# A change to a kernel

A Trainium2 kernel in raw Bass. Each change is traced through the code before it is run; then its result is given, and at the end why.

## The inputs

From the reference program:

~~~python
D_MODEL = 1024
BATCH = 1
SEQ = 4096
DEPTH = 1
DEC_BATCH = 8
DEC_SEQ = 8
PAST_LEN = 1024
PAGE_SIZE = 128
HEAD_DIM = 64
ROT_DIM = HEAD_DIM // 4
ROPE_THETA = 500000.0
EPS = 1e-6
A_HEADS = 6
A_KV_HEADS = 2
DILATED_PATTERNS = ((128, 1), (512, 4), (2048, 16))
WIN_MAX = max(w for w, _ in DILATED_PATTERNS)
B_HEADS = 6
B_KV_HEADS = 2
IDX_HEADS = 8
IDX_DIM = 64
TOPK_MAX = 256
Q_BLOCK = 128
C_HEADS = 4
MEM_LEN = 256
A_Q = A_HEADS * HEAD_DIM
A_KV = A_KV_HEADS * HEAD_DIM
B_Q = B_HEADS * HEAD_DIM
B_KV = B_KV_HEADS * HEAD_DIM
C_Q = C_HEADS * HEAD_DIM
MIX_WIDTH = A_Q + B_Q + C_Q
SPLIT_SIZES = (A_Q, A_KV, A_KV, A_Q, B_Q, B_KV, B_KV, IDX_HEADS * IDX_DIM, IDX_DIM, IDX_HEADS, B_Q, C_Q, C_Q)
SPLIT_POINTS = tuple(int(v) for v in np.cumsum(SPLIT_SIZES)[:-1])
IN_WIDTH = sum(SPLIT_SIZES)
kernel_name = 'hymba_dilated_dsa_memory_step'
_drawn_inputs = setup_inputs
def setup_inputs(seed: int = 0) -> dict:
    key = jax.random.key(seed)
    ks = jax.random.split(key, 20)
    f32 = jnp.float32
    n_pages = PAST_LEN // PAGE_SIZE
    n_phys = (DEC_BATCH * n_pages * 5) // 4
    lw = min(WIN_MAX, PAST_LEN)
    nrm = lambda k, shape, scale=1.0: jax.random.normal(k, shape, f32) * scale
    page_table = jax.random.permutation(ks[10], n_phys)[: DEC_BATCH * n_pages].reshape(DEC_BATCH, n_pages).astype(jnp.int32)
    return {
        'x_prompt': nrm(ks[0], (BATCH, SEQ, D_MODEL)),
        'x_sample': nrm(ks[1], (DEC_BATCH, DEC_SEQ, D_MODEL)),
        'mem_prompt': nrm(ks[2], (BATCH, MEM_LEN, D_MODEL)),
        'cache_win_k': nrm(ks[3], (DEPTH, DEC_BATCH, lw, A_KV_HEADS, HEAD_DIM)),
        'cache_win_v': nrm(ks[4], (DEPTH, DEC_BATCH, lw, A_KV_HEADS, HEAD_DIM)),
        'cache_dsa_k': nrm(ks[5], (DEPTH, n_phys, PAGE_SIZE, B_KV_HEADS, HEAD_DIM)),
        'cache_dsa_v': nrm(ks[6], (DEPTH, n_phys, PAGE_SIZE, B_KV_HEADS, HEAD_DIM)),
        'cache_idx_k': nrm(ks[7], (DEPTH, n_phys, PAGE_SIZE, IDX_DIM)),
        'cache_mem_k': nrm(ks[8], (DEPTH, DEC_BATCH, MEM_LEN, C_HEADS, HEAD_DIM)),
        'cache_mem_v': nrm(ks[9], (DEPTH, DEC_BATCH, MEM_LEN, C_HEADS, HEAD_DIM)),
        'page_table': page_table,
        'g_in': 1.0 + nrm(ks[11], (DEPTH, D_MODEL), 0.01),
        'w_in': nrm(ks[12], (DEPTH, D_MODEL, IN_WIDTH), D_MODEL ** -0.5),
        'w_out': nrm(ks[13], (DEPTH, MIX_WIDTH, D_MODEL), MIX_WIDTH ** -0.5),
        'g_mem': 1.0 + nrm(ks[14], (DEPTH, D_MODEL), 0.01),
        'w_mem_kv': nrm(ks[15], (DEPTH, D_MODEL, 2 * C_Q), D_MODEL ** -0.5),
        'g_final': 1.0 + nrm(ks[16], (D_MODEL,), 0.01),
    }
def setup_inputs(seed=0):
    import zlib
    import numpy as np
    out = dict(_drawn_inputs(seed))
    spreads = {}
    factors = {'g_in': 5.516, 'g_mem': 5.765, 'g_final': 5.715}
    for name, (base, spread) in spreads.items():
        noise = np.random.default_rng([zlib.crc32(name.encode()), seed]).standard_normal(out[name].shape)
        drawn = base * np.exp(spread * noise) if base else spread * noise
        out[name] = __import__('jax').numpy.asarray(drawn.astype(out[name].dtype))
    for name, factor in factors.items():
        out[name] = (out[name] * factor).astype(out[name].dtype)
    return out
~~~

## The kernel

This version passes the check below. Parts that the changes do not touch are left out, as marked.

~~~python
from contextlib import ExitStack
import numpy as np
import concourse.bass as bass
from concourse import mybir
F32 = mybir.dt.float32
BF16 = mybir.dt.bfloat16
U16 = mybir.dt.uint16
I32 = mybir.dt.int32
ALU = mybir.AluOpType
ACT = mybir.ActivationFunctionType
AX = mybir.AxisListType
P = 128
# ... lines 13 to 19 left out
PAGE = 128
# ... lines 21 to 24 left out
TOPK = 256
# ... lines 26 to 39 left out
def project_memory(nc, ins, outs, scr):
    with ExitStack() as ctx:
        def sb(name, shape, dt=F32):
            return ctx.enter_context(nc.sbuf_tensor("m_" + name, shape, dt))
        def sem(name):
            return ctx.enter_context(nc.semaphore("m_" + name))
# ... lines 46 to 78 left out
        def _(act):
            act.wait_ge(loaded, 64)
            for t in range(2):
                act.activation(junk[:, t, :], x[:, t, :], ACT.Square, accum_out=ssq[:, t:t + 1]).then_inc(squared, 1)
# ... lines 83 to 89 left out
        def _(dve):
            dve.wait_ge(loaded, 64)
            for k in range(KD):
                dve.tensor_scalar(w[:, k, :], w[:, k, :], g[:, k:k + 1], None, ALU.mult).then_inc(w_scaled, 1)
            dve.wait_ge(squared, 2)
            dve.tensor_scalar(ms[:, :], ssq[:, :], 1.0 / D, EPS, ALU.mult, ALU.add).then_inc(mean_done, 1)
# ... lines 96 to 123 left out
def project_tokens(nc, ins, outs, scr):
    NLAST = NT // 2
    with ExitStack() as ctx:
        def sb(name, shape, dt=F32):
            return ctx.enter_context(nc.sbuf_tensor("t_" + name, shape, dt))
        def sem(name):
            return ctx.enter_context(nc.semaphore("t_" + name))
# ... lines 131 to 159 left out
        def heads(p, a, n, b=None):
# ... lines 161 to 165 left out
        def _(sp):
# ... lines 167 to 190 left out
            def step(u, p, t, ahead):
# ... lines 192 to 204 left out
            step(0, 0, 0, 2)
            step(0, 1, 1, 3)
            with sp.Fori(1, NLAST - 1) as u:
                step(u, 0, 2 * u, 2 * u + 2)
                step(u, 1, 2 * u + 1, 2 * u + 3)
            u = NLAST - 1
            step(u, 0, 2 * u, "sample")
            step(u, 1, 2 * u + 1, None)
# ... lines 213 to 218 left out
        def _(act):
            def square(u, p):
                act.wait_ge(x_in[p], 16 * (u + 1))
                act.activation(junk[:, :], x[:, p, :], ACT.Square, accum_out=ssq[:, p:p + 1]).then_inc(squared, 1)
# ... lines 223 to 251 left out
            def step(u, p, start=False, prev=None, ahead=None):
# ... lines 253 to 264 left out
            step(0, 0, start=True, ahead=(0, 1))
            step(0, 1, start=True, prev=(0, 0), ahead=(1, 0))
            with act.Fori(1, NLAST) as u:
                step(u, 0, prev=(u - 1, 1), ahead=(u, 1))
                step(u, 1, prev=(u, 0), ahead=(u + 1, 0))
            step(NLAST, 0, prev=(NLAST - 1, 1))
# ... lines 271 to 273 left out
        def _(dve):
            def mean(u, p):
                dve.wait_ge(squared, 2 * u + p + 1)
                dve.tensor_scalar(ms[:, p:p + 1], ssq[:, p:p + 1], 1.0 / D, EPS, ALU.mult, ALU.add)\
# ... lines 278 to 287 left out
            def rotate(u, p, t):
# ... lines 289 to 292 left out
                for pair, part in ((True, 0), (False, 16)):
                    n = 16 if pair else 9
                    v = heads(p, AQ, 8, BQ) if pair else heads(p, IQ, 9)
                    ta, tb = turned_a[:, part:part + n, :], turned_b[:, part:part + n, :]
# ... lines 297 to 305 left out
                    dve.tensor_tensor(ta, v, trig(0, 16), ALU.mult)
                    dve.tensor_tensor(cut(tb, 0, 8), cut(v, 8, 16), trig(16, 24), ALU.mult)
                    last = dve.tensor_tensor(cut(tb, 8, 16), cut(v, 0, 8), trig(24, 32), ALU.mult)
                    last.then_inc(rope_step, 1)
                dve.wait_ge(rope_step, 2 * (2 * u + p + 1))
                dve.tensor_tensor(heads(p, AQ, 8, BQ), turned_a[:, 0:16, :].rearrange("q (s h) d -> q s h d", s=2),
                                  turned_b[:, 0:16, :].rearrange("q (s h) d -> q s h d", s=2), ALU.add)
                dve.tensor_tensor(heads(p, IQ, 9), turned_a[:, 16:25, :], turned_b[:, 16:25, :], ALU.add)
                dve.tensor_scalar(z[:, p, IW:IW + 8], z[:, p, IW:IW + 8], IDX_SCALE, None, ALU.mult)\
# ... lines 315 to 323 left out
            def gates(u, p):
                dve.wait_ge(exp_done, 3 * (2 * u + p + 1))
                dve.tensor_scalar(sig[:, :], sig[:, :], 1.0, None, ALU.add).then_inc(gate_step, 1)
# ... lines 327 to 329 left out
                for s, (a, n) in zip((0, 384, 768), ((AG, 384), (BG, 384), (CG, 256))):
                    last = dve.tensor_tensor(z[:, p, a:a + n], z[:, p, a:a + n], sig[:, s:s + n], ALU.mult)
                last.then_inc(gated, 1)
            def step(prev=None, prev_t=None, ahead=None, start=False, x_start=False):
# ... lines 334 to 349 left out
            for k in range(KD):
                dve.tensor_scalar(w[:, k, :], w[:, k, :], g[:, k:k + 1], None, ALU.mult).then_inc(w_scaled, 1)
            step(ahead=(0, 1), x_start=True)
            step(prev=(0, 0), prev_t=0, ahead=(1, 0), start=True)
            step(prev=(0, 1), prev_t=1, ahead=(1, 1), start=True)
            with dve.Fori(1, NLAST - 1) as u:
                step(prev=(u, 0), prev_t=2 * u, ahead=(u + 1, 0))
                step(prev=(u, 1), prev_t=2 * u + 1, ahead=(u + 1, 1))
            u = NLAST - 1
            step(prev=(u, 0), prev_t=2 * u, ahead=(u + 1, 0))
            step(prev=(u, 1), prev_t=2 * u + 1)
            step(prev=(NLAST, 0), prev_t=NT)
# ... lines 362 to 366 left out
                    if k % 4 == 0 and not start:
                        pe.wait_ge(xT_ready, 2 * (2 * u + p) + k // 4 - 1)
                    mm = pe.transpose(xp[k // 4][:, k % 4, :], x[:, p, k * P:(k + 1) * P], ident[:, :])
                    if k % 4 == 3:
                        mm.then_inc(x_turned, 1)
            def turn_z(u, p, start=False):
                pe.wait_ge(roped, 2 * u + p + 1)
                pe.wait_ge(pairs_packed, 4 * (2 * u + p + 1))
                cols = [z[:, p, IQ + P * i:IQ + P * (i + 1)] for i in range(4)]
                cols += [packed[:, p, i, :] for i in range(6)]
                cols += [z[:, p, CQ + P * i:CQ + P * (i + 1)] for i in range(2)]
                cols += [z[:, p, AK:AK + P], z[:, p, BK:BK + P], packed[:, p, 6, :]]
                for i, c in enumerate(cols):
                    if i % 4 == 0 and not (start and i < 8):
                        pe.wait_ge(qT_ready, 4 * (2 * u + p) + i // 4 - 1)
                    mm = pe.transpose(tp[i // 4 % 2][:, i % 4, :], c, ident[:, :])
                    if i % 4 == 3 or i == T_N - 1:
                        mm.then_inc(z_turned, 1)
            def tile(u, p, prev=None, ahead=None, start=False, prev_start=False):
                pe.wait_ge(xT_ready, 2 * (2 * u + p) + 2)
                for c, (a, n) in enumerate(ZCHUNKS):
                    if c == 2 and prev:
                        turn_z(*prev, start=prev_start)
                    if c == 5 and ahead:
                        turn_x(*ahead)
                    if not (start and c < 2):
                        pe.wait_ge(z_out, NZ * (2 * u + p) + c - 1)
                    for k in range(KD):
                        mm = pe.matmul(zp[(NZ * p + c) % 2][:, 0:n], xT[:, p, k, :], w[:, k, a:a + n],
                                       start=(k == 0), stop=(k == KD - 1))
                    mm.then_inc(z_ready, 1)
            pe.wait_ge(const_in, 48)
            turn_x(0, 0, start=True)
            pe.wait_ge(w_scaled, KD)
            tile(0, 0, ahead=(0, 1), start=True)
            tile(0, 1, prev=(0, 0), ahead=(1, 0), prev_start=True)
            with pe.Fori(1, NLAST) as u:
                tile(u, 0, prev=(u - 1, 1), ahead=(u, 1))
                tile(u, 1, prev=(u, 0), ahead=(u + 1, 0))
            tile(NLAST, 0, prev=(NLAST - 1, 1))
            turn_z(NLAST, 0)
class Tally:
    def __init__(self, sem, credit, per, tiles):
        self.sem, self.credit, self.per = sem, credit, per
        self.base = [credit + sum(p * n for p, n in zip(per[:g], tiles[:g])) for g in range(len(per))]
    def at(self, g, j, k):
        if isinstance(j, int):
            return self.base[g] + j * self.per[g] + k
        return j * self.per[g] + (self.base[g] + k)
class Attend:
    def __init__(self, kind, head, chunks):
        self.kind, self.head, self.chunks = kind, head, chunks
        if kind == "C":
            self.slot, self.half, self.out = T_CQ + head // 2, head % 2, (12 + head) * HD
        else:
            self.slot, self.half = (T_AQ if kind == "A" else T_BQ) + head % 3, head // 3
            self.out = (head if kind == "A" else 6 + head) * HD
def spans(lo, hi):
    return [(c, min(512, hi - c)) for c in range(lo, hi, 512)]
class Group:
    def __init__(self, tiles, idx, b_chunks, a_chunks, kinds):
        self.tiles, self.idx = tiles, idx
        self.width = sum(w for _, w in idx)
        order = (0, 3, 1, 4, 2, 5)
        self.heads = []
        if "B" in kinds:
            self.heads += [Attend("B", h, b_chunks) for h in order]
        self.n_b = len(self.heads)
        a_heads = [Attend("A", h, a_chunks) for h in order] if "A" in kinds else []
        c_heads = [Attend("C", h, [(0, MEM)]) for h in range(4)] if "C" in kinds else []
        while a_heads or c_heads:
            self.heads += a_heads[:1] + c_heads[:1]
            a_heads, c_heads = a_heads[1:], c_heads[1:]
        self.n_idx = 8 * len(idx)
        self.first = [0]
        for a in self.heads:
            self.first.append(self.first[-1] + len(a.chunks))
        self.n_att = self.first[-1]
# ... lines 445 to 455 stand in the diff
    WB = max([sum(w for _, w in a.chunks) for g in groups for a in g.heads if a.kind == "B"] + [W])
    SW = max(sum(w for _, w in a.chunks) for g in groups for a in g.heads)
    topk = any(a.kind == "B" for g in groups for a in g.heads)
    lastw = io["causal_width"]
    ptw = R if nseq == 1 else nseq * (R // nseq * (nseq + 1))
    with ExitStack() as ctx:
        def sb(name, shape, dt=F32):
            return ctx.enter_context(nc.sbuf_tensor(f"{tag}_{name}", shape, dt))
        def tally(name, credit, per):
            return Tally(ctx.enter_context(nc.semaphore(f"{tag}_{name}")), credit, [per(g) for g in groups], tiles)
        io["open"](ctx, sb)
        ident, q_sb = io["ident"], io["q"]
        S = sb("S", [R, 2, SW])
        PT = sb("PT", [P, 2, 4, ptw])
        o_sb = sb("o", [R, D])
        mc = sb("mc", [R, 2, 8])
        mjunk = sb("mjunk", [R, 2, 8])
        negm = sb("negm", [R, 2])
        lsum = sb("lsum", [R, 2])
        linv = sb("linv", [R, 2])
        zero_bias = sb("zero_bias", [R, MEM])
        if topk:
            X = sb("X", [R, W])
            relu = sb("relu", [R, 4, 512])
            Y = sb("Y", [R, W])
            GE = Y[:, :].bitcast(BF16)[:, 0:W]
            GT = Y[:, :].bitcast(BF16)[:, W:2 * W]
# ... lines 483 to 488 stand in the diff
            top8 = sb("top8", [R, 8])
            pick = sb("pick", [R, 8])
        SC = [ctx.enter_context(nc.psum_tensor(f"{tag}_SC{i}", [P, 512], F32)) for i in range(4)]
        TP = [ctx.enter_context(nc.psum_tensor(f"{tag}_TP{i}", [P, 4, R], F32)) for i in range(2)]
        OP = [ctx.enter_context(nc.psum_tensor(f"{tag}_OP{i}", [P, 512], F32)) for i in range(2)]
        n_heads = lambda g: len(g.heads)
        n_att = lambda g: g.n_att
        s_ready = tally("s_ready", 1, lambda g: g.s_all)
        relu_ready = tally("relu_ready", 1, lambda g: g.n_idx)
        idx_added = tally("idx_added", 4, lambda g: g.n_idx)
        s_biased = tally("s_biased", 1, n_att)
        max_ready = tally("max_ready", 1, n_heads)
        exp_done = tally("exp_done", 1, n_heads)
        p_turned = tally("p_turned", 1, n_att)
        pT_ready = tally("pT_ready", 2, n_att)
        pv_done = tally("pv_done", 2, n_att)
        inv_ready = tally("inv_ready", 1, n_heads)
        o_out = tally("o_out", 2, n_heads)
        step = tally("step", 1, lambda g: LINKS if g.idx else 0)
        q_in = tally("q_in", 16, lambda g: 32 if g.idx else 0)
        ac_in = tally("ac_in", 16, lambda g: 64 if g.n_att > g.first[g.n_b] else 0)
        b_in = tally("b_in", 16, lambda g: 32 if g.n_b else 0)
        bias_in = tally("bias_in", 16, lambda g: 16 if g.n_a else 0)
        causal_in = tally("causal_in", 16, lambda g: 16 if g.idx else 0)
        iw_in = tally("iw_in", 16, lambda g: 16 if g.idx else 0)
        o_stored = tally("o_stored", 16, lambda g: 32 if g.n_att > g.first[g.n_b] else 0)
        ob_stored = tally("ob_stored", 16, lambda g: 16 if g.n_b else 0)
        const_in = ctx.enter_context(nc.semaphore(f"{tag}_const_in"))
        keys_in = [ctx.enter_context(nc.semaphore(f"{tag}_keys_in{g}")) for g in range(len(groups) // 2 if io["n_keys"] else 0)]
        set_up = ctx.enter_context(nc.semaphore(f"{tag}_set_up"))
        passed = ctx.enter_context(nc.semaphore(f"{tag}_passed"))
        copied = ctx.enter_context(nc.semaphore(f"{tag}_copied"))
        sems = dict(s_ready=s_ready, s_biased=s_biased, idx_added=idx_added, step=step, q_in=q_in, ac_in=ac_in,
                    b_in=b_in, bias_in=bias_in, causal_in=causal_in, iw_in=iw_in, o_stored=o_stored, ob_stored=ob_stored, o_out=o_out,
                    const_in=const_in, keys_in=keys_in, copied=copied, passed=passed, set_up=set_up)
        block = ctx.enter_context(nc.Block())
        def wait(eng, t, g, j, k):
            eng.wait_ge(t.sem, t.at(g, j, k))
        def index_items(G):
            return [(2 * h2 + half, c0, w) for h2 in range(4) for c0, w in G.idx for half in range(2)]
        def over_tiles(eng, g, body):
            if groups[g].tiles == 1:
                body(g, 0)
# ... lines 532 to 537 stand in the diff
                      inv_ready, o_out, step, q_in, ac_in, b_in, bias_in, causal_in, iw_in, o_stored, ob_stored):
                pool.sem_inc(t.sem, t.credit)
            pool.memset(zero_bias[:, :], 0.0).then_inc(set_up, 1)
            if nseq > 1:
                pool.memset(PT[:, :, :, :], 0.0).then_inc(set_up, 1)
            else:
                pool.memset(q_sb[:, :, :], 0.0).then_inc(set_up, 1)
        @block.sync
        def _(sp):
            if topk:
                sp.dma_start(pow2[:, :], io["pow2"][0:R, :]).then_inc(const_in, 16)
                sp.dma_start(ranks[:, :], io["ranks"][0:R, :]).then_inc(const_in, 16)
            else:
                sp.sem_inc(const_in, 32)
            io["sync"](sp, sems, o_sb)
        @block.tensor
        def _(pe):
            def bank_free(g, j, n):
                G = groups[g]
                m = n - 4
                if m < 0:
                    wait(pe, s_biased, g, j, 0)
                    if not groups[g - 1].heads:
                        wait(pe, relu_ready, g, j, 0)
                elif m < G.n_idx:
                    wait(pe, relu_ready, g, j, m + 1)
                else:
                    wait(pe, s_biased, g, j, m - G.n_idx + 1)
            def scores(kind, slot, half, c0, w, bank):
                for n in range(nseq):
                    mm = pe.matmul(bank[0:R, 0:w], io["query"](kind, slot, half, n), io["key"](kind, slot, half, n, c0, w),
                                   start=(n == 0), stop=(n == nseq - 1))
                mm.then_inc(s_ready.sem, 1)
            def head_scores(g, j, a):
                G = groups[g]
                A = G.heads[a]
                if a == G.n_b:
                    wait(pe, ac_in, g, j, 64)
                if a == 0 and G.n_b:
                    wait(pe, b_in, g, j, 32)
                for i, (c0, w) in enumerate(A.chunks):
                    n = G.n_idx + G.first[a] + i
                    bank_free(g, j, n)
                    scores(A.kind, A.slot, A.half, c0, w, SC[n % 4])
            def values(g, j, a, i):
                G = groups[g]
                A = G.heads[a]
                n = G.first[a] + i
                c0, w = A.chunks[i]
                if i == 0:
                    wait(pe, o_out, g, j, a - 1)
                wait(pe, pT_ready, g, j, n + 1)
                last_chunk = i == len(A.chunks) - 1
                for b in range(w // P):
                    for q in range(nseq):
                        lhs = PT[:, n % 2, b, q * R:(q + 1) * R] if nseq > 1 else PT[:, n % 2, b, :]
                        mm = pe.matmul(OP[a % 2][0:R, 0:HD], lhs, io["value"](A, q, c0 // P + b),
                                       start=(i == 0 and b == 0 and q == 0),
                                       stop=(last_chunk and b == w // P - 1 and q == nseq - 1))
                mm.then_inc(pv_done.sem, 1)
            def head_values(g, j, a):
# ... lines 599 to 604 stand in the diff
                    s0 = c0 - A.chunks[0][0]
                    for b in range(w // P):
                        mm = pe.transpose(TP[n % 2][:, b, :], S[:, a % 2, s0 + b * P:s0 + (b + 1) * P],
                                          ident[0:R, 0:R])
                    mm.then_inc(p_turned.sem, 1)
# ... lines 610 to 615 stand in the diff
                    wait(pe, q_in, g, j, 32)
                    for n, (h, c0, w) in enumerate(index_items(G)):
                        bank_free(g, j, n)
# ... lines 619 to 628 stand in the diff
                if io["n_keys"] and g % 2 == 0 and g < len(groups) - 1:
                    pe.wait_ge(keys_in[g // 2], io["n_keys"])
                over_tiles(pe, g, tile)
        @block.scalar
        def _(act):
            def head(g, j, a):
                G = groups[g]
                A = G.heads[a]
                n_cols = sum(w for _, w in A.chunks)
                wait(act, max_ready, g, j, a + 1)
                act.activation(S[:, a % 2, 0:n_cols], S[:, a % 2, 0:n_cols], ACT.Exp, bias=negm[:, a % 2:a % 2 + 1],
                               accum_out=lsum[:, a % 2:a % 2 + 1]).then_inc(exp_done.sem, 1)
                for i, (c0, w) in enumerate(A.chunks):
                    n = G.first[a] + i
                    wait(act, pv_done, g, j, n - 1)
                    wait(act, p_turned, g, j, n + 1)
                    nb = w // P
                    if nseq == 1:
                        src, dst = TP[n % 2][:, 0:nb, :], PT[:, n % 2, 0:nb, :]
                    else:
                        src = TP[n % 2][:, 0:nb, :].rearrange("p b (n t) -> p b n t", n=nseq)
                        dst = PT[:, n % 2, 0:nb, :].rearrange("p b (n x) -> p b n x", n=nseq)[:, :, :, 0:R // nseq]
                    act.activation(dst, src, ACT.Copy).then_inc(pT_ready.sem, 1)
            def out(g, j, a):
                A = groups[g].heads[a]
                if a == 0 and groups[g].n_b:
                    wait(act, ob_stored, g, j, 0)
                if a == groups[g].n_b:
                    wait(act, o_stored, g, j, 0)
                wait(act, pv_done, g, j, groups[g].first[a + 1])
                wait(act, inv_ready, g, j, a + 1)
                act.activation(o_sb[:, A.out:A.out + HD], OP[a % 2][0:R, 0:HD], ACT.Copy,
                               scale=linv[:, a % 2:a % 2 + 1]).then_inc(o_out.sem, 1)
            def tile(g, j):
                G = groups[g]
                for n, (h, c0, w) in enumerate(index_items(G)):
                    wait(act, idx_added, g, j, n - 3)
                    wait(act, s_ready, g, j, n + 1)
                    act.activation(relu[:, n % 4, 0:w], SC[n % 4][0:R, 0:w], ACT.Relu).then_inc(relu_ready.sem, 1)
                for a in range(len(G.heads)):
                    head(g, j, a)
                    if a:
                        out(g, j, a - 1)
                if G.heads:
                    out(g, j, len(G.heads) - 1)
            for g in range(len(groups)):
                over_tiles(act, g, tile)
        @block.vector
# ... lines 677 to 683 stand in the diff
                base = A.chunks[0][0]
                if a == G.n_b:
                    wait(dve, bias_in, g, j, 16)
                for i, (c0, w) in enumerate(A.chunks):
                    n = G.first[a] + i
                    if i == 0:
                        wait(dve, p_turned, g, j, G.first[a - 1] if a >= 2 else 0)
                    wait(dve, s_ready, g, j, G.n_idx + n + 1)
                    dve.sem_inc(passed, 1)
                    bias = {"A": io["biasA"], "B": biasB if topk else None, "C": zero_bias}[A.kind]
                    dve.tensor_tensor_reduce(S[:, a % 2, c0 - base:c0 - base + w], SC[(G.n_idx + n) % 4][0:R, 0:w],
                                             bias[:, c0 - base:c0 - base + w], SCALE, FAR, ALU.add, ALU.max,
                                             mc[:, a % 2, i:i + 1]).then_inc(s_biased.sem, 1)
                wait(dve, s_biased, g, j, G.first[a + 1])
                k = len(A.chunks)
                dve.tensor_scalar(mjunk[:, a % 2, 0:k], mc[:, a % 2, 0:k], -1.0, None, ALU.mult, ALU.min,
                                  accum_out=negm[:, a % 2:a % 2 + 1]).then_inc(max_ready.sem, 1)
            def inverse(g, j, a):
                wait(dve, exp_done, g, j, a + 1)
                if a >= 2:
                    wait(dve, o_out, g, j, a - 1)
                else:
                    wait(dve, o_out, g, j, 0)
                dve.reciprocal(linv[:, a % 2:a % 2 + 1], lsum[:, a % 2:a % 2 + 1]).then_inc(inv_ready.sem, 1)
            def tile(g, j):
                G = groups[g]
                nb, L = len(G.idx), G.width
                lk = [0]
                def link(ins):
                    lk[0] += 1
                    ins.then_inc(step.sem, 1)
                    wait(dve, step, g, j, lk[0])
                def index_scores():
                    wait(dve, iw_in, g, j, 16)
                    last = {}
                    for n, (h, c0, w) in enumerate(index_items(G)):
                        x, r = X[:, c0:c0 + w], relu[:, n % 4, 0:w]
                        wait(dve, relu_ready, g, j, n + 1)
                        if c0 not in last:
                            dve.tensor_scalar(x, r, io["iw"][:, 0:1], None, ALU.mult).then_inc(idx_added.sem, 1)
                        else:
                            wait(dve, idx_added, g, j, last[c0] + 1)
                            dve.scalar_tensor_tensor(x, r, io["iw"][:, h:h + 1], x, ALU.mult, ALU.add)\
                                .then_inc(idx_added.sem, 1)
                        last[c0] = n
                    wait(dve, idx_added, g, j, G.n_idx)
                def bracket():
                    link(dve.tensor_reduce(c(RMIN), X[:, 0:L], AX.X, ALU.min))
                    wait(dve, causal_in, g, j, 16)
                    link(dve.tensor_tensor(X[:, L - lastw:L], X[:, L - lastw:L], io["causal"], ALU.add))
                    link(dve.tensor_reduce(c(RMAX), X[:, 0:L], AX.X, ALU.max))
                    link(dve.tensor_tensor(c(RANGE), c(RMAX), c(RMIN), ALU.subtract))
# ... lines 736 to 742 stand in the diff
                        link(dve.tensor_scalar(GE[:, 0:L], X[:, 0:L], c(MID), None, ALU.is_ge, ALU.add,
                                               accum_out=c(CNT)))
# ... lines 745 to 762 stand in the diff
                    link(dve.tensor_tensor(c(KTH), c(KTH), c(FEW), ALU.mult))
                    dve.scalar_tensor_tensor(c(CUT), c(HI), c(MANY), c(KTH), ALU.mult, ALU.add)
                    link(dve.scalar_tensor_tensor(c(FLOOR), c(LO), c(MANY), c(KTH), ALU.mult, ALU.add))
                def rank_equals():
                    dve.tensor_scalar(GT[:, 0:L], X[:, 0:L], c(CUT), None, ALU.is_gt, ALU.add, accum_out=c(C2))
                    link(dve.tensor_scalar(GE[:, 0:L], X[:, 0:L], c(FLOOR), None, ALU.is_ge))
                    link(dve.tensor_scalar(c(REST), c(C2), -1.0, float(TOPK), ALU.mult, ALU.add))
                    link(dve.tensor_tensor_scan(rank[:, 0:L], GE[:, 0:L], GT[:, 0:L], 0.0, ALU.add, ALU.subtract))
                def make_bias():
                    link(dve.scalar_tensor_tensor(biasB[:, 0:L], rank[:, 0:L], c(REST), GT[:, 0:L],
                                                  ALU.is_le, ALU.max))
                    link(dve.tensor_tensor(biasB[:, 0:L], biasB[:, 0:L], GE[:, 0:L], ALU.mult))
                    link(dve.tensor_scalar(biasB[:, 0:L], biasB[:, 0:L], 1.0, -NEG, ALU.subtract, ALU.mult))
                    link(dve.tensor_tensor(biasB[:, L - lastw:L], biasB[:, L - lastw:L], io["causal"], ALU.add))
                    assert lk[0] == LINKS, lk
                if nb:
# ... lines 779 to 798 stand in the diff
            dve.wait_ge(set_up, 2)
            for g in range(len(groups)):
                over_tiles(dve, g, tile)
def attend_prompt(nc, ins, outs, scr):
    NG, TG = NT // 4, 4
    upto = lambda g: spans(0, 512 * (g + 1))
    window = lambda g: spans(512 * max(0, g - 4), 512 * (g + 1))
    groups = []
    for g in range(NG):
        groups.append(Group(1, upto(g), upto(g - 1), window(g), "ABC" if g else "AC"))
        groups.append(Group(TG - 1, upto(g), upto(g), window(g), "ABC"))
    groups.append(Group(1, [], upto(NG - 1), [], "B"))
    t = {}
    S0 = WINDOW + 3 * P
    def opened(ctx, sb):
        for name, shape in (("akT", [P, SEQ]), ("bkT", [P, SEQ]), ("ikT", [P, SEQ]), ("av", [P, NT, P]),
                            ("bv", [P, NT, P]), ("ckT", [P, 2, MEM]), ("cv", [P, 2, MEM]), ("ident", [P, P]),
                            ("q", [P, 24, P]), ("iw", [P, 8]), ("biasA", [P, 5 * 512]), ("causal", [P, 512])):
            t[name] = sb(name, shape)
        io.update(ident=t["ident"], q=t["q"], biasA=t["biasA"], causal=t["causal"][:, :], iw=t["iw"])
    def key(kind, slot, half, n, c0, w):
        if kind == "C":
            return t["ckT"][:, slot - T_CQ, c0:c0 + w]
        return t[{"I": "ikT", "A": "akT", "B": "bkT"}[kind]][:, c0:c0 + w]
    def value(A, n, blk):
        if A.kind == "C":
            return t["cv"][:, blk, A.head * HD:(A.head + 1) * HD]
        return t["av" if A.kind == "A" else "bv"][:, blk, A.half * HD:(A.half + 1) * HD]
    def sync(sp, sems, o_sb):
        qkT = scr["qkT"]
        def load(which, g, j):
            rows = bass.ts(TG * g + j, P)
            def queries(lo, hi, sem):
                for half in range(2):
                    sp.dma_start(t["q"][HD * half:HD * half + HD, 2 * lo + half:2 * hi:2, :],
                                 qkT[bass.ds((TG * g + j) * P + HD * half, HD), lo * P:hi * P]
                                 .rearrange("p (s c) -> p s c", c=P)).then_inc(sems[sem].sem, 16)
            if which == "q":
                queries(T_IQ, T_AQ, "q_in")
            elif which == "iw":
                sp.dma_start(t["iw"][:, :], scr["iw"][rows, :]).then_inc(sems["iw_in"].sem, 16)
            elif which == "b":
                queries(T_BQ, T_CQ, "b_in")
            elif which == "ac":
                queries(T_AQ, T_BQ, "ac_in")
                queries(T_CQ, T_AK, "ac_in")
            elif which == "bias":
                n = 512 * min(g + 1, 5)
                off = S0 - (512 * min(g, 4) + j * P)
                sp.dma_start(t["biasA"][:, 0:n], ins["window"][:, bass.ds(off, n)]).then_inc(sems["bias_in"].sem, 16)
            elif which == "causal":
                sp.dma_start(t["causal"][:, :], ins["causal"][bass.ts(j, P), :]).then_inc(sems["causal_in"].sem, 16)
        def wait(name, g, j, k):
            sp.wait_ge(sems[name].sem, sems[name].at(g, j, k))
        def tile(s, j, four, jt, nxt):
            G = groups[s]
            if nxt:
                wait("s_ready", s, j, G.n_idx)
                load("q", *nxt)
                wait("idx_added", s, j, G.n_idx)
                load("iw", *nxt)
            if G.idx:
                if G.n_b:
                    wait("s_ready", s, j, G.s_b)
                load("b", four, jt)
            if G.n_b:
                wait("o_out", s, j, G.n_b)
                sp.dma_start(scr["o"][bass.ts(TG * four + jt - 1, P), 384:768], o_sb[:, 384:768])\
                    .then_inc(sems["ob_stored"].sem, 16)
            if nxt:
                wait("s_biased", s, j, G.n_a)
                sp.sem_inc(sems["passed"], 1)
                load("bias", *nxt)
                wait("s_ready", s, j, G.s_all)
                load("ac", *nxt)
            if G.idx:
                wait("o_out", s, j, len(G.heads))
                for a, b in ((0, 384), (768, 1024)):
                    sp.dma_start(scr["o"][bass.ts(TG * four + jt, P), a:b], o_sb[:, a:b])\
                        .then_inc(sems["o_stored"].sem, 16)
            if nxt:
                wait("step", s, j, LINKS)
# ... lines 881 to 915 left out
def attend_sampled(nc, ins, outs, scr, tag, kinds):
    R, KEYS = NDEC, PAST + P
# ... lines 918 to 922 left out
    with ExitStack() as ctx:
        def sb(name, shape, dt=F32):
            return ctx.enter_context(nc.sbuf_tensor(f"{tag}k_{name}", shape, dt))
        def sem(name):
            return ctx.enter_context(nc.semaphore(f"{tag}k_{name}"))
# ... lines 928 to 950 left out
        with ExitStack() as inner:
            nat = inner.enter_context(nc.sbuf_tensor(f"{tag}k_nat", [P, PAGES, P], F32))
            nat2 = inner.enter_context(nc.sbuf_tensor(f"{tag}k_nat2", [P, PAGES, P], F32))
            table = inner.enter_context(nc.sbuf_tensor(f"{tag}k_table", [1, NSEQ * PAGES], I32))
            NBANK = 4 if paged else 3
            tr = [inner.enter_context(nc.psum_tensor(f"{tag}k_tr{i}", [P, 512], F32)) for i in range(NBANK)]
            passed, cleared, once_in, table_in, loaded, turned, kT_ready, masked = (
                sem(n) for n in ("passed", "cleared", "once_in", "table_in", "loaded", "turned", "kT_ready", "masked"))
# ... lines 959 to 966 left out
            def _(sp):
# ... lines 968 to 982 left out
                def sequence(n, start):
                    if not start:
                        sp.wait_ge(turned, NBANK * n)
                        sp.sem_inc(passed, 1)
                    if paged:
                        for b in range(PAGES):
                            page = sp.value_load(table[0:1, bass.ds(n * PAGES + b, 1)], min_val=0,
                                                 max_val=ins["cache_idx_k"].shape[0] // PAGE - 1)
# ... lines 991 to 1016 left out
            def _(pe):
                def sequence(n, start):
                    pe.wait_ge(loaded, LOADS * (n + 1))
                    for i in range(4 * NBANK):
# ... lines 1021 to 1024 left out
                        elif paged:
# ... lines 1026 to 1047 left out
        def sync(sp, sems, o_sb):
            for name in ("q_in", "b_in") if paged else ("ac_in",):
                sp.sem_inc(sems[name].sem, 64)
# ... lines 1051 to 1056 left out
            sp.wait_ge(sems["o_out"].sem, sems["o_out"].at(last, 0, len(groups[last].heads)))
# ... lines 1058 to 1062 left out
        io.update(key=key, value=value, sync=sync)
        attend(nc, tag, R, NSEQ, groups, io)
def project_out(nc, ins, outs, scr):
    NLAST = NT // 2
    with ExitStack() as ctx:
        def sb(name, shape, dt=F32):
            return ctx.enter_context(nc.sbuf_tensor("f_" + name, shape, dt))
        def sem(name):
            return ctx.enter_context(nc.semaphore("f_" + name))
# ... lines 1072 to 1131 left out
        def _(dve):
            def mix(u, p, start):
                dve.wait_ge(t_in[p], 48 * (u + 1))
                dve.tensor_tensor(o[:, p, :], o[:, p, :], gate[:, p, :], ALU.mult).then_inc(mixed, 1)
# ... lines 1136 to 1140 left out
            def residual(u, p, start):
                for i in range(2):
# ... lines 1143 to 1145 left out
                    dve.tensor_tensor(h[:, p, i * 512:(i + 1) * 512], zp[2 * p + i][:, :],
                                      x[:, p, i * 512:(i + 1) * 512], ALU.add).then_inc(h_ready, 1)
                dve.wait_ge(squared, 2 * u + p + 1)
                dve.tensor_scalar(ms[:, p:p + 1], ssq[:, p:p + 1], 1.0 / D, EPS, ALU.mult, ALU.add)\
# ... lines 1150 to 1153 left out
                dve.tensor_tensor(y[:, p, :], y[:, p, :], gf[:, :], ALU.mult).then_inc(y_ready, 1)
# ... lines 1155 to 1167 left out
        def _(act):
            def norm(u, p, start):
                act.wait_ge(h_ready, 4 * u + 2 * p + 2)
                act.activation(junk[:, :], h[:, p, :], ACT.Square, accum_out=ssq[:, p:p + 1]).then_inc(squared, 1)
# ... lines 1172 to 1212 left out
def shape_tables():
# ... lines 1214 to 1229 left out
    pow2 = np.tile(2.0 ** -np.arange(ROUNDS + 1), (P, 1)).astype(f)
# ... lines 1231 to 1249 left out
def kernel(**inputs):
# ... lines 1251 to 1266 left out
    for name, a in given.items():
        a = _np.ascontiguousarray(a)
        arrays[f"in_{name}"] = a
        ins[name] = nc.dram_tensor(f"in_{name}", a.shape, _mybir.dt.from_np(a.dtype), kind="ExternalInput").ap()
# ... lines 1271 to 1278 left out
~~~

## The check

Each version is built for the chip and then run in the instruction-level simulator with its race detector on. The run must end, and the outputs must be finite and agree with the reference within bounds. A version can fail by a data race, a semaphore race, a deadlock, NaN or inf, wrong values, a read of memory that it has not written, or a refusal by the build. The simulator fills memory that was never written with NaN and refuses most reads of bytes that still belong to an earlier tile. The race detector takes semaphore waits and drains, with what follows from them, as order. Queue order serves between TensorE's matmuls and transposes, except in the row-tile case below; on another engine it does not order a compute instruction's write after an earlier compute instruction's read, whatever the distance. It also counts as data races, when nothing orders them, two engines on one PSUM bank and 32-partition quadrant, reads included; two matmuls from different row tiles of one tiling mode into one bank and quadrant; and two Pool instructions in which different Q7 cores both read or both write the same 16 partitions, the cores being counted from each operand's start partition. A wait on an engine's compute instruction covers its earlier compute instructions. Most reads of SBUF or PSUM bytes last written under another tensor's name are refused, padding included.

## Change 1, to the kernel above

~~~diff
--- before.py
+++ after.py
@@ -445,11 +445,14 @@
         self.s_all = self.n_idx + self.n_att
         self.n_a = max([self.first[i + 1] for i, a in enumerate(self.heads) if a.kind == "A"], default=0)
         self.s_b = self.n_idx + self.first[self.n_b]
+        self.tail = max(self.n_b, len(self.heads) - 5)
     def part(self, a, lo, hi, n):
         at = lambda k: n * (self.first[k] - self.first[lo]) // (self.first[hi] - self.first[lo])
         return (at(a), at(a + 1)) if lo <= a < hi else (0, 0)
-ROUNDS = 24
-LINKS = 6 + 3 * ROUNDS + 17
+FEW_ROUNDS, ROUNDS = 12, 24
+ASKED = 6 + 3 * FEW_ROUNDS + 4
+MORE = 1 + 3 * (ROUNDS - FEW_ROUNDS) + 4
+LINKS = ASKED + 2 + MORE + 14
 def attend(nc, tag, R, nseq, groups, io):
     tiles = [g.tiles for g in groups]
     W = max([g.width for g in groups] + [512])
@@ -483,6 +486,7 @@
             rank = sb("rank", [R, W], U16)
             biasB = sb("biasB", [R, WB], BF16)
             col = sb("col", [R, 24])
+            undone = sb("undone", [1, 1], I32)
             wtab = sb("wtab", [R, ROUNDS + 1])
             pow2 = sb("pow2", [R, ROUNDS + 1])
             ranks = sb("ranks", [R, 8])
@@ -532,6 +536,7 @@
             else:
                 with eng.Fori(0, groups[g].tiles) as j:
                     body(g, j)
+        RMIN, RMAX, RANGE, MID, MARGIN, CNT, STEP, HI, LO, KTH, RK, FEW, MANY, T1, CUT, C2, REST, FLOOR = range(18)
         @block.gpsimd
         def _(pool):
             for t in (s_ready, relu_ready, idx_added, s_biased, max_ready, exp_done, p_turned, pT_ready, pv_done,
@@ -599,6 +604,9 @@
                 G = groups[g]
                 A = G.heads[a]
                 wait(pe, exp_done, g, j, a + 1)
+                if G.idx and a == G.tail + 1:
+                    wait(pe, step, g, j, ASKED + 2)
+                    pe.sem_inc(passed, 1)
                 for i, (c0, w) in enumerate(A.chunks):
                     n = G.first[a] + i
                     wait(pe, pT_ready, g, j, n - 1)
@@ -610,6 +618,10 @@
                     if i:
                         values(g, j, a, i - 1)
                 values(g, j, a, len(A.chunks) - 1)
+            def count_undone(g, j):
+                wait(pe, step, g, j, ASKED)
+                pe.matmul(TP[0][0:1, 0, 0:1], col[:, MANY:MANY + 1], col[:, MANY:MANY + 1], start=True, stop=True)\
+                    .then_inc(step.sem, 1)
             def tile(g, j):
                 G = groups[g]
                 if G.n_idx:
@@ -619,10 +631,14 @@
                         scores("I", T_IQ + h // 2, h % 2, c0, w, SC[n % 4])
                 if G.heads:
                     head_scores(g, j, 0)
+                elif G.idx:
+                    count_undone(g, j)
                 for a in range(len(G.heads)):
                     if a + 1 < len(G.heads):
                         head_scores(g, j, a + 1)
                     head_values(g, j, a)
+                    if G.idx and a == G.tail:
+                        count_undone(g, j)
             pe.wait_ge(const_in, io["n_const"])
             pe.wait_ge(set_up, io["n_set_up"])
             for g in range(len(groups)):
@@ -677,7 +693,6 @@
         def _(dve):
             def c(i):
                 return col[:, i:i + 1]
-            RMIN, RMAX, RANGE, MID, MARGIN, CNT, STEP, HI, LO, KTH, RK, FEW, MANY, T1, CUT, C2, REST, FLOOR, BIG = range(19)
             def head(g, j, a):
                 G = groups[g]
                 A = G.heads[a]
@@ -736,7 +751,9 @@
                     dve.tensor_scalar(wtab[:, :], pow2[:, :], c(RANGE), None, ALU.mult)
                     dve.scalar_tensor_tensor(c(T1), c(RMIN), -1.0, c(RMAX), ALU.mult, ALU.max)
                     link(dve.scalar_tensor_tensor(c(MID), c(RANGE), 0.5, c(RMIN), ALU.mult, ALU.add))
-                    link(dve.scalar_tensor_tensor(c(MARGIN), c(T1), 2.0 ** -21, wtab[:, ROUNDS:ROUNDS + 1],
+                    margin(FEW_ROUNDS)
+                def margin(n):
+                    link(dve.scalar_tensor_tensor(c(MARGIN), c(T1), 2.0 ** -21, wtab[:, n:n + 1],
                                                   ALU.mult, ALU.add))
                 def rounds(k0, k1):
                     for k in range(k0, k1):
@@ -745,18 +762,34 @@
                         link(dve.tensor_scalar(c(STEP), c(CNT), float(TOPK), 0.5, ALU.is_ge, ALU.subtract))
                         link(dve.scalar_tensor_tensor(c(MID), c(STEP), wtab[:, k + 1:k + 2], c(MID),
                                                       ALU.mult, ALU.add))
-                def find_value():
+                def count_above():
                     dve.tensor_tensor(c(HI), c(MID), c(MARGIN), ALU.add)
                     link(dve.tensor_tensor(c(LO), c(MID), c(MARGIN), ALU.subtract))
+                    link(dve.tensor_scalar(GT[:, 0:L], X[:, 0:L], c(HI), None, ALU.is_gt, ALU.add, accum_out=c(CNT)))
+                    link(dve.tensor_scalar(c(RK), c(CNT), -1.0, float(TOPK), ALU.mult, ALU.add))
+                    link(dve.tensor_scalar(c(MANY), c(RK), 8.0, None, ALU.is_gt))
+                def go_on():
+                    assert lk[0] == ASKED, lk
+                    lk[0] += 1
+                    wait(dve, step, g, j, lk[0])
+                    dve.sem_inc(passed, 1)
+                    link(dve.tensor_copy(undone[:, :], TP[0][0:1, 0, 0:1]))
+                    dve.sem_inc(passed, 1)
+                    more = dve.value_load(undone[0:1, 0:1], min_val=0, max_val=R)
+                    with dve.If(more > 0):
+                        margin(ROUNDS)
+                        rounds(FEW_ROUNDS, ROUNDS)
+                        count_above()
+                        dve.sem_inc(passed, 1)
+                    with dve.Else():
+                        dve.sem_inc(step.sem, MORE)
+                    wait(dve, step, g, j, lk[0])
+                def find_value():
                     link(dve.tensor_scalar(Y[:, 0:L], X[:, 0:L], c(HI), FAR, ALU.is_gt, ALU.mult))
                     link(dve.tensor_tensor(Y[:, 0:L], Y[:, 0:L], X[:, 0:L], ALU.add))
                     dve.sem_inc(passed, 1)
                     link(dve.max(top8[:, :], Y[:, 0:L]))
-                def find_rank():
-                    link(dve.tensor_scalar(GT[:, 0:L], X[:, 0:L], c(HI), None, ALU.is_gt, ALU.add, accum_out=c(CNT)))
-                    link(dve.tensor_scalar(c(RK), c(CNT), -1.0, float(TOPK), ALU.mult, ALU.add))
                     dve.tensor_scalar(c(FEW), c(RK), 8.0, None, ALU.is_le)
-                    dve.tensor_scalar(c(MANY), c(RK), 8.0, None, ALU.is_gt)
                     link(dve.tensor_scalar(pick[:, :], ranks[:, :], c(RK), None, ALU.is_equal))
                     link(dve.tensor_tensor_reduce(pick[:, :], pick[:, :], top8[:, :], 1.0, 0.0, ALU.mult, ALU.add,
                                                   c(KTH)))
@@ -779,20 +812,20 @@
                     index_scores()
                     bracket()
                 n_heads = len(G.heads)
-                tail = 0 if n_heads == 0 else max(G.n_b, n_heads - 4)
-                ends = (find_value, find_rank, rank_equals, make_bias)
+                tail = G.tail
+                ends = (count_above, go_on, find_value, rank_equals, make_bias)
                 for a in range(n_heads):
                     head(g, j, a)
                     if a:
                         inverse(g, j, a - 1)
                     if nb and a < tail:
-                        rounds(*G.part(a, 0, tail, ROUNDS))
+                        rounds(*G.part(a, 0, tail, FEW_ROUNDS))
                     elif nb:
                         ends[a - tail]()
                 if n_heads:
                     inverse(g, j, n_heads - 1)
                 elif nb:
-                    rounds(0, ROUNDS)
+                    rounds(0, FEW_ROUNDS)
                     for end in ends:
                         end()
             dve.wait_ge(const_in, io["n_const"])
~~~

### Trace

1. The hunks in order.
- H1: adds `self.tail = max(self.n_b, len(self.heads) - 5)`.
- H1, constants: `FEW_ROUNDS` 12, `ROUNDS` 24, `ASKED` = 6+36+4 = 46, `MORE` = 1+36+4 = 41, `LINKS` = 46+2+41+14 = 103. These set the per-tile count of `step`.
- H2: new SBUF tensor `undone` [1,1] I32.
- H3 and H7: the column names move to the outer scope and `BIG` is dropped.
- H4: in PE `head_values`, at `a == G.tail + 1`, a wait on `step` at `ASKED + 2`.
- H5: PE `count_undone` waits `step` at `ASKED`, multiplies `col[:, MANY]` by itself into `TP[0][0:1, 0, 0:1]`, and increments `step`.
- H6: it is called after `head_values(tail)`, or at once in a group with an index and no heads.
- H8: `bracket` ends in `margin(FEW_ROUNDS)`.
- H9: new `count_above` and `go_on` (reads `TP[0]`, writes `undone`, `If`/`Else`); `find_rank` is merged into `find_value`.
- H10: five ends, 12 rounds spread over heads 0 to `tail`-1.

2. Link count up to `go_on`. `bracket` has RMIN, causal, RMAX, RANGE, MID and margin: 6. Twelve rounds give 36. `count_above` links LO, GT, RK, MANY: 4. The total is 46 and meets `assert lk[0] == ASKED`. The PE increment makes 47 and the copy 48. Tracing the `If` body adds 1+36+4, giving 89. `find_value` links Y, Y, top8, pick, reduce, then lines left out, then KTH and FLOOR. The old count 17 was 4 (value) + rank + 3 + 4, so rank had 6: GT, RK, pick, reduce, KTH, FLOOR. The new rest is 3+4+3+4 = 14, total 103, equal to `LINKS`.

3. Ends per group. "ABC" groups have 16 heads, `n_b` 6, so tail = 11 and ends fall on heads 11 to 15. Group 0 ("AC") has 10 heads, tail 5, ends on 5 to 9. The last group has no index, so `nb` is 0 and PE skips the new calls. All five indices of `ends` are in range. The groups of `attend_sampled` are left out.

4. Can PE and DVE wait on each other? With tail = 11, PE issues `head_scores(12)`, `head_values(11)`, then `count_undone`, which waits for 46. DVE runs `head(11)`, `inverse(10)`, `count_above`; these need scores of head 11, `exp_done` of head 10 and `o_out` of head 8, all issued without 46. DVE then runs `head(12)`: scores 12 are issued ahead of PE's wait for 46, and `p_turned` at `first[11]` is met. `inverse(11)` needs `o_out` at 10, head 9's output, which ACT gives after `head(10)`. Then `go_on` waits 47, given by the PE matmul. PE goes on to `head_scores(13)`, whose `bank_free` may wait on chunks of head 12 (issued by DVE before `go_on`). For a 5-chunk A head, chunk 4 of a head waits on chunk 0 of the same head.

5. That last case, tested. The order after the six B heads is A,C,A,C,A,C,A,C,A,A, so heads 6,8,10,12,14,15 are A and 13 is C with one chunk. `head_scores(13)` waits only on a chunk of head 12. PE then waits 48, which `go_on` gives. `head_scores(14)` comes after that and its fifth chunk needs DVE `head(14)`, which needs `p_turned` of head 12, issued earlier. Head 12's fifth chunk is issued before `head_values(11)` and needs DVE `head(12)` chunk 0, which needs `p_turned` at `first[11]` only; DVE reaches it after `count_above`, which asks nothing of PE. No cycle forms.

6. The write into `TP[0]` against ACT's copies. ACT reads `TP[n % 2]` and increments `pT_ready`. `head_values(11)` ends with `values(.., last)`, which holds `wait(pe, pT_ready, g, j, n + 1)` for the last chunk, and ACT's earlier copies are covered by it. So every ACT read of both `TP` banks is complete before `count_undone`. `start=True` clears bits only in the `TP[0]` bank, which holds no accumulation; `OP` lies in other tensors.

7. DVE's read of `TP[0]`. It follows `wait(dve, step, .., 47)`, so the matmul is complete. The next PE transposes are in `head_values(12)`, behind `wait(pe, step, g, j, ASKED + 2)`, the copy's increment. ACT's next read follows `p_turned` of those transposes. The Trainium skill, "PSUM — Partial Sum Buffer", forbids two engines on one bank and quadrant; these waits keep the three apart. In a headless indexed group, if the sampled code has one, the next transposes belong to a later group, whose lines are left out; its B heads need DVE `head` after `make_bias`, which would order them.

8. `col[:, MANY]`. DVE writes it at link 46, PE reads after waiting 46. The `If` body rewrites it after the wait for 47, so after PE's read. The next tile's write follows in DVE order after the same wait. Operands are fp32 SBUF [R,1], output [1,1] in PSUM; the sum of 0/1 squares is a count up to R.

9. `undone`. The copy converts fp32 to I32, and `link` waits 48 before `value_load`. The following `sem_inc(passed)` and the load are sequencer work. The next tile's write comes after many waits. The range 0..R holds.

10. Semaphore values across the branch. In the `If` arm increments run 49 to 89, each waited. In the `Else` arm `dve.sem_inc(step.sem, MORE)` jumps 48 to 89. Is a wait open to two increments? PE waits for 48. The link increment reaches 48, and DVE waited for it and passed `sem_inc(passed, 1)` before the jump, so the jump is ordered after it. PE's wait for 46 is met by link 46 only: the next increment is PE's own. DVE's wait for 47 has one source. SP waits `LINKS`, met by the last link. Both arms leave 89, so `Tally.at` stays true on every trip.

11. Same-engine hazards. In `count_above`, HI is unlinked but covered by LO's link. `GT` aliases the upper half of `Y` and `GE` the lower; all writes are linked. `margin(ROUNDS)` overwrites MARGIN after linked reads. FEW is covered by pick's link. `RK` and `MANY` are written before `find_value` reads them.

12. Values. After 12 rounds the threshold lies within `wtab[12]` = range·2^-12 of MID, and MARGIN includes it. Count above HI is below 256, so RK ≥ 1. If no row has RK > 8, the RK-th largest value at or below HI, taken from `top8`, is the exact cut. Otherwise all rows continue 12 more rounds from the unchanged MID with `wtab[13..24]`, the old result. Rows with fewer than 256 causal keys give RK > 8 and take the long arm, as before.

13. Weighing. Link counts agree, no wait cycle appears, the `TP[0]` accesses are ordered and both arms leave the same semaphore value. The riskiest new access is DVE's read of `TP[0]` between PE's transposes, closed by `wait(pe, step, g, j, ASKED + 2)`. The jump of 41 in `Else` is next, ordered after the wait for 48. The forecast is a pass.

Verdict before the run: it passes the check (chance of passing: 66 in 100).

### Result

The version passed the check.

## Why change 1 passed

A near version failed with a data race:

~~~text
PsumBankConflict: PSUM bank conflict (core 0): PE WRITE(p_OP0) and the earlier Activation READ(p_OP0) both use PSUM bank 6, partitions 0-31, and nothing orders them: the earlier instruction is Activation instruction #558 and engine PE is only synchronized with Activation instructions through #557.
Prior Instruction I-16896 : ACT Activation wait:S[p_inv_ready]>=6 out=[dt.float32@p_o_set+64:[[1024, 128], [1, 64]]] in=[dt.float32@p_OP0_set:[[512, 128], [1, 64]], 0, dt.float32@p_linv_set:[[2, 128], [1, 1]], 0] func=ActivationFunctionType.Copy  update:S[p_o_out]++1
[cut]
~~~

From that version to this one:

~~~diff
--- before.py
+++ after.py
@@ -605,4 +605,7 @@
                 A = G.heads[a]
                 wait(pe, exp_done, g, j, a + 1)
+                if G.idx and a == G.tail + 1:
+                    wait(pe, step, g, j, ASKED + 2)
+                    pe.sem_inc(passed, 1)
                 for i, (c0, w) in enumerate(A.chunks):
                     n = G.first[a] + i
@@ -618,5 +621,5 @@
             def count_undone(g, j):
                 wait(pe, step, g, j, ASKED)
-                pe.matmul(OP[0][0:1, 256:257], col[:, MANY:MANY + 1], col[:, MANY:MANY + 1], start=True, stop=True)\
+                pe.matmul(TP[0][0:1, 0, 0:1], col[:, MANY:MANY + 1], col[:, MANY:MANY + 1], start=True, stop=True)\
                     .then_inc(step.sem, 1)
             def tile(g, j):
@@ -771,5 +774,5 @@
                     wait(dve, step, g, j, lk[0])
                     dve.sem_inc(passed, 1)
-                    link(dve.tensor_copy(undone[:, :], OP[0][0:1, 256:257]))
+                    link(dve.tensor_copy(undone[:, :], TP[0][0:1, 0, 0:1]))
                     dve.sem_inc(passed, 1)
                     more = dve.value_load(undone[0:1, 0:1], min_val=0, max_val=R)
~~~

The riskiest place is the PSUM bank that `count_undone` borrows. In a group with heads it writes `TP[0]` right after `head_values(tail)`, whose last `values` call holds `wait(pe, pT_ready, g, j, n + 1)`. That wait covers every ACT copy out of `TP`. After it, `wait(pe, step, g, j, ASKED + 2)` holds the next transposes until DVE's copy is done.

The near version wrote `OP[0][0:1, 256:257]`. In group 0, `tail` is 5. The message's `p_inv_ready>=6` is credit 1 plus `a + 1`, so `a` = 4. That is A head 1, with `out` 64 and `OP[0]`, matching `p_o_set+64` and bank 6. ACT issues `out(4)` after `head(5)`. PE has waited for head 5's last `pT_ready` (likely #557) and for `o_out` at 4, which covers heads 0 to 3. Nothing orders I-16896 against the PE write. By elimination that write is the `count_undone` matmul, since the bank's next regular writer is protected: head 6's `values` waits `o_out` at 5.

Columns 256:257 and 0:64 are disjoint, but the message counts bank and partitions 0-31. The Trainium skill, "PSUM — Partial Sum Buffer", agrees that two engines collide per bank and quadrant, whatever the address. Chip behaviour: not run.

The trace in hindsight. Steps 6 and 7 decided it: `pT_ready` before the `TP[0]` write, 48 after DVE's read.
Step 2: "then lines left out" is false; KTH follows the reduce directly. The sum 14 stands.
Step 5: "waits only on a chunk of head 12" holds for windows of 4 or 5 chunks; in group 1 it is head 9's chunk. "`first[11]` only" omits the `s_ready` wait.
Step 11: "all writes are linked" is false for the `GT` write in `rank_equals`, which is covered by the link of the `GE` write after it.
Step 12: "fewer than 256 causal keys give RK > 8" is false; 250 keys above HI give RK = 6.
Steps 3 and 7 rested on left-out sampled groups, step 9 on unnamed waits; the pass settles these and, if that arm ran, the `Else` jump for the simulator.

To carry over. When a new matmul borrows spare columns of a PSUM tensor already in use, find each other engine's last access to that bank and check that a wait on the PE side covers that very instruction. Add a wait that holds the bank's next regular writer until the borrowed value has been read, unless the waits already there do so.
